# A change to a kernel

A Trainium2 kernel in raw Bass. Each change is traced through the code before it is run; then its result is given, and at the end why.

## The inputs

From the reference program:

~~~python
D_MODEL = 1024
BATCH = 1
SEQ = 256
DEPTH = 2
DEC_BATCH = 8
DEC_SEQ = 1
PAST_LEN = 2048
PAGE_SIZE = 128
D_MIX = D_MODEL
D_CONV = D_MIX // 2
D_LRU = D_MIX - D_CONV
N_LRU_HEADS = 8
LRU_HEAD_DIM = D_LRU // N_LRU_HEADS
SHORT_CONV_W = 3
LRU_CONV_W = 4
LRU_C = 8.0
D_IN = 3 * D_CONV + 2 * D_LRU
N_MEM = 256
N_MEM_HEADS = 4
MEM_HEAD_DIM = D_MODEL // N_MEM_HEADS
D_FF = 2816
N_EXPERTS = 8
TOP_K = 2
D_FF_EXPERT = 1408
N_DENSE = (DEPTH + 1) // 2
N_MOE = DEPTH // 2
EPS = 1e-6
kernel_name = 'hybrid_shortconv_rglru_xattn_moe_step'
~~~

The reference program's inputs, by name, type and shape:

~~~text
x_prompt: float32 [1, 256, 1024]
x_sample: float32 [8, 1, 1024]
state_shortconv: float32 [2, 8, 2, 512]
state_lru_conv: float32 [2, 8, 3, 512]
state_lru_h: float32 [2, 8, 512]
cache_mem_k: float32 [2, 8, 256, 4, 256]
cache_mem_v: float32 [2, 8, 256, 4, 256]
mem_prompt: float32 [1, 256, 1024]
norm_mix: float32 [2, 1024]
w_in: float32 [2, 1024, 2560]
w_short_conv: float32 [2, 3, 512]
w_lru_conv: float32 [2, 4, 512]
b_lru_conv: float32 [2, 512]
w_lru_a: float32 [2, 8, 64, 64]
b_lru_a: float32 [2, 512]
w_lru_x: float32 [2, 8, 64, 64]
b_lru_x: float32 [2, 512]
lru_lambda: float32 [2, 512]
norm_conv_out: float32 [2, 512]
norm_lru_out: float32 [2, 512]
w_mix_out: float32 [2, 1024, 1024]
norm_xattn: float32 [2, 1024]
norm_mem: float32 [2, 1024]
w_q: float32 [2, 1024, 1024]
w_k: float32 [2, 1024, 1024]
w_v: float32 [2, 1024, 1024]
w_o: float32 [2, 1024, 1024]
norm_ffn: float32 [2, 1024]
w_ff_gate: float32 [1, 1024, 2816]
w_ff_up: float32 [1, 1024, 2816]
w_ff_down: float32 [1, 2816, 1024]
w_router: float32 [1, 1024, 8]
w_moe_gate: float32 [1, 8, 1024, 1408]
w_moe_up: float32 [1, 8, 1024, 1408]
w_moe_down: float32 [1, 8, 1408, 1024]
norm_final: float32 [1024]
~~~

## The kernel

This version passes the check below. Parts that the changes do not touch are left out, as marked.

~~~python
import concourse.bass as bass
from concourse import mybir
from contextlib import ExitStack
import numpy as np
D = 1024
KT = D // 128
SEQ, DEC = 256, 8
T = SEQ + DEC
DEPTH = 2
G = 4
NZ = 20
MEM = 256
# ... lines 13 to 15 left out
E, FE = 8, 1408
FET = FE // 128
# ... lines 18 to 36 left out
CAPS = (96, 64)
SLOT0 = (0, CAPS[0])
SLOTS = sum(CAPS)
GRP = CAPS[0] // 32
HALF = 2
UPW, DNQ = FE // 4, D // 4
# ... lines 43 to 48 left out
def moe_rows(u):
    kind, _, j = moe_phase(u)
    return (3 * j, min(3, FET - 3 * j)) if kind == "down" else (2 * j, 2)
# ... lines 52 to 71 left out
def build(nc, x_in, mem_in, pk_in, dense_in, gu_in, down_in, moe_in, lru_in, router_in, cache_in,
# ... lines 73 to 77 left out
    with ctx:
# ... lines 79 to 110 left out
        def at(name, offset, shape, dt=f32):
            size = int(np.prod(shape[1:])) * (2 if dt == bf16 else 4)
            assert offset + size <= AREA * 4, name
            return nc.alloc_sbuf_tensor_at(name, shape, dt, offset=base + offset)
# ... lines 115 to 122 left out
        kts = [at(f"kt{i}", o, [128, KT, MEM]) for i, o in enumerate((24576, 16384))]
        vt = at("vt", 32768, [128, MT, D])
        z = at("z", 40960, [128, NZ, T])
        sq = at("sq", 40960, [128, KT, T])
        xc, rg, ig, av = (at(nm, 62080 + 4224 * i, [128, G, T]) for i, nm in enumerate(("xc", "rg", "ig", "av")))
        th = at("th", 40960, [128, G, T])
        hs = at("hs", 45184, [128, G, T])
        hf = at("hf", 71040, [128, KT, T])
        qt = at("qt", 40960, [128, KT, T])
        sq_d = at("sq_d", 71040, [128, KT, T])
        xq = at("xq", 61696, [128, 2, KT, T], f32r)
        qm = at("qm", 49408, [128, KT, DEC, 32])
        pr = [at(f"pr{i}", 57600 + 2048 * i, [128, 2, MEM]) for i in range(2)]
        ptr = [at(f"ptr{i}", 61696 + 2048 * i, [128, MT, SEQ]) for i in range(2)]
        ptm = at("ptm", 65792, [128, MT, HEADS, DEC, 32])
        ps_s = at("ps_s", 73984, [128, MEM])
        o_s = at("o_s", 75008, [128, D])
        h_hi = at("h_hi", 24576, [128, FFT, T], f32r)
        h_lo = at("h_lo", 47808, [128, FFT, T], f32r)
        sg = [at(f"sg{i}", 71040 + 1056 * i, [128, T]) for i in range(2)]
        hff = [at(f"hff{i}", 73152 + 1056 * i, [128, T]) for i in range(2)]
        dsc = at("dsc", 80512, [128, T])
        xb = at("xb", 49408, [128, 2, KT, T], f32r)
        xb_hi, xb_lo = xb[:, 0], xb[:, 1]
        xs = at("xs", 66304, [128, KT, 2 * DEC], f32r)
        ht = at("ht", 0, [128, 2, 2, D], f32r)
        hts = at("hts", 16384, [128, D], f32r)
# ... lines 150 to 161 stand in the diff
        rw = at("rw", 25600, [128, KT, E])
        iot_i = at("iot_i", 34080, [128, 128], i32)
        wsum = at("wsum", 34592, [128, E])
        top = at("top", 34688, [128, 3, 8])
        topi = at("topi", 34784, [128, 3, 8], u32)
        topf = at("topf", 34880, [128, 3, 8])
        m1 = at("m1", 80576, [128, 3, E])
        m2 = at("m2", 80672, [128, 3, E])
        msk = at("msk", 35168, [128, 3, E], bf16)
        gt = at("gt", 80768, [128, 3, 4])
        tri = at("tri", 35296, [128, 128], bf16)
        one_b = at("one_b", 35552, [128, 128], bf16)
        cnt = at("cnt", 80832, [128, 8])
        valid = at("valid", 35840, [128, 3, E])
        one_8 = at("one_8", 35936, [128, 128], bf16)
        tri_8 = at("tri_8", 36192, [128, 128], bf16)
        rtk = at("rtk", 80864, [128, 3])
        rsk = at("rsk", 80896, [128, 3])
        slot_vs = at("slot_v", 80928, [128, 2, 2, 2])
        strip_vs = at("strip_v", 80960, [128, 2, GRP, 2])
        iot = at("iot", 79488, [128, 128])
        moved = at("moved", 76032, [128, E, E])
        moves = at("moves", 76288, [128, 3, E, E])
        load = at("load", 77056, [128, E])
        loads = at("loads", 77088, [128, E])
        place_u = at("place_u", 77120, [128, E], u32)
# ... lines 188 to 194 left out
        ps = ctx.enter_context(nc.psum_tensor("ps", [128, 8, 512], f32))
# ... lines 196 to 232 left out
        oh_ready, ga_mm, ga_cp, oht_mm, oht_cp, small_mm, small_cp = (sem(n) for n in (
# ... lines 234 to 266 left out
        def gather_bank(g):
            return (2, 5, 6, 7)[g]
# ... lines 269 to 279 left out
        def over_pair(row):
            w = row.shape[-1]
            return row[:].unsqueeze(1).to_broadcast([128, 2, w])
# ... lines 283 to 393 left out
        def _(pool):
# ... lines 395 to 421 left out
            for l in range(DEPTH):
# ... lines 423 to 427 left out
                for m in range(2):
                    for half in range(2):
                        q = slice(64 * half, 64 * half + 64)
# ... lines 431 to 450 left out
                if l == DEPTH - 1:
# ... lines 452 to 459 left out
                    pool.memset(hts[:].bitcast(f32), 0.0).then_inc(consts, 1)
                    pool.memset(sel[:].bitcast(f32), 0.0).then_inc(consts, 1)
# ... lines 462 to 472 left out
                if l:
                    for j in range(4):
# ... lines 475 to 481 left out
                        elif j == 1:
# ... lines 483 to 487 left out
        def _(act):
# ... lines 489 to 495 left out
            def hi_of(off, k, s):
                c, w = halves(k)[s]
                m = 2 * k + s
                act.activation(whi[m % 4][:, 0:w], raw[:, k % RAWS, c:c + w], ACT.Copy).then_inc(hi_done, 1)
# ... lines 500 to 514 left out
            def norm_hi(name, src, dst, ks=range(0, KT, 2)):
                for k in ks:
                    act.wait_ge(n_h, nh_of(name, k + 2))
                    act.activation(dst[:, k:k + 2], src(k), ACT.Copy).then_inc(n_hi, 1)
            def stage_hi(name, dst, k):
                act.activation(dst[:, k], x[:, k], ACT.Copy, scale=stage_gain(name, k)).then_inc(x_h, 1)
            def mem_hi(l, ks):
                for k in ks:
                    c = PK["g_mem"] + k
                    act.activation(m_hi[:, k], memn[:, k], ACT.Copy, scale=pk[:, l, c:c + 1]).then_inc(m_h, 1)
# ... lines 525 to 529 left out
            def attn_hi(l, h):
                act.wait_ge(ov_mm, HEADS * l + h + 1)
                act.activation(a_hi[:, HT * h:HT * h + 2, 0:SEQ], ps[:, 2 + h % 2, :].rearrange(
                    "p (a t) -> p a t", a=2), ACT.Copy).then_inc(at_hi, 1)
# ... lines 534 to 536 left out
            act.activation(whi[0][:, 0:DW // 2], raw[:, 0, 0:DW // 2], ACT.Copy).then_inc(hi_done, 1)
# ... lines 538 to 554 left out
            for l in range(DEPTH):
# ... lines 556 to 568 left out
                def mem_col():
                    act.wait_ge(rc_mm, 1)
                    act.activation(rcol[:], ps[:, 6, 0:4], ACT.Copy).then_inc(rc_cp, 1)
# ... lines 572 to 594 left out
                def short_conv_base():
                    act.wait_ge(cx_done, l + 1)
                    for t in range(G):
                        act.activation(z[:, ZX + t], z[:, ZC + t], ACT.Copy,
# ... lines 599 to 617 left out
                def valued(j, body=None):
                    def run():
# ... lines 620 to 623 left out
                        for t in range(MT):
                            ins = act.activation(vt[:, t, j * 256:j * 256 + 256], ps[:, 2 * (k % 2) + t, 0:256],
                                                 ACT.Copy, scale=rcol[:, 2 * t:2 * t + 1])
# ... lines 627 to 682 left out
                for g in range(2):
                    act.activation(a_hi[:, :, SEQ + 4 * g:SEQ + 4 * g + 4], sample_out(g), ACT.Copy).then_inc(at_hi, 1)
# ... lines 685 to 697 left out
                def token_major(j):
                    c = slice(256 * j, 256 * j + 256)
                    b = (4, 5, 6) if j < 3 else (7, 1, 0)
                    for t in range(2):
                        act.wait_ge(tk_mm, 3 * j + t + 1)
                        act.activation(ht[:, t, :, c], ps[:, b[t], :].rearrange("p (h c) -> p h c", h=2),
                                       ACT.Copy).then_inc(tk_cp, 1)
                    act.wait_ge(tk_mm, 3 * j + 3)
                    act.activation(hts[0:2 * DEC, c], ps[0:2 * DEC, b[2], 0:256], ACT.Copy).then_inc(tk_cp, 1)
# ... lines 707 to 751 left out
            def gathered(n, groups, w):
                for g in groups:
                    act.wait_ge(ga_mm, n * 4 + (g + 1))
                    act.activation(xg[:, 2 * g:2 * g + 2, 0:w], ps[:, gather_bank(g), 0:2 * SLOTS].rearrange(
                        "p (a c) -> p a c", a=2)[:, :, 0:w], ACT.Copy).then_inc(ga_cp, 1)
            act.wait_ge(g_in, 1)
            act.activation(gt[:, :, 1], gt[:, :, 0], ACT.Exp).then_inc(g_exp, 1)
            gathered(0, (0, 1), CAPS[0])
# ... lines 760 to 762 left out
            with act.Fori(0, rounds) as r:
                for p in range(4):
# ... lines 765 to 776 left out
                    def hidden_out(e):
                        for t0, t1, b in ((0, 5, 6), (10, 11, 5)):
                            act.wait_ge(hx_mm, it * 6 + (3 * e + (1 if t0 == 0 else 3)))
                            act.activation(hx[e][:, t0:t1], ps[:, b, 0:(t1 - t0) * CAPS[0]].rearrange(
                                "p (a c) -> p a c", c=CAPS[0])[:, :, 0:CAPS[e]], ACT.Copy).then_inc(hx_cp, 1)
                    def y_hi():
                        act.wait_ge(moe_used, it * PAIR_CHUNKS + 20)
                        b = y_banks(0)[0]
                        act.activation(a_hi[0:CAPS[0], 0:3, 0:DNQ],
                                       ps[0:CAPS[0], b:b + 2, :].rearrange("p b (q c) -> p (b q) c", c=DNQ)[:, 0:3],
                                       ACT.Copy, scale=slot_vs[0:CAPS[0], p % 2, 0, 0:1]).then_inc(y_h, 1)
                    def y_hi_moved():
                        act.wait_ge(y_t, it + 1)
                        act.activation(a_hi[0:CAPS[0], 3, 0:DNQ], yt[0:CAPS[0]], ACT.Copy).then_inc(y_h, 1)
                    def y_hi_halves():
                        act.wait_ge(moe_used, it * PAIR_CHUNKS + 24)
                        b = y_banks(1)[0]
                        for h in range(HALF):
                            q = slice(64 * h, 64 * h + 64)
                            act.activation(a_hi[q, 4 + 2 * h:6 + 2 * h, 0:DNQ],
                                           ps[q, b, :].rearrange("p (q c) -> p q c", c=DNQ), ACT.Copy,
                                           scale=slot_vs[q, p % 2, 1, 0:1]).then_inc(y_h, 1)
                    if p == 0:
                        gathered(it, (2, 3), SLOTS)
                    gate(0)
                    if p == 0:
                        act.wait_ge(small_mm, r + 1)
                        act.activation(xg[:, 0:4, SLOT0[1]:SLOTS], ps[:, 7, 0:4 * CAPS[1]].rearrange("p (k c) -> p k c", k=4),
                                       ACT.Copy).then_inc(small_cp, 1)
                    hidden_out(0)
                    gate(1)
# ... lines 808 to 816 stand in the diff
            for j in range(2):
                act.wait_ge(scat_add, rounds * 32 + (2 * j + 2))
                square(sq_f[:, 2 * j:2 * j + 2], x[:, 2 * j:2 * j + 2])
            for k in range(4, KT):
                act.wait_ge(scat_add, rounds * 32 + (k + 1))
                square(sq_f[:, k], x[:, k])
            act.wait_ge(n_ss, order["fin"] + 1)
            act.activation(rt[:, 0:QT], ps[:, 0, 0:QT], ACT.Sqrt, bias=epsb[:, 0:1], scale=1.0 / D).then_inc(n_rt, 1)
            for k in range(4, KT):
                c = PK["g_fin"] + k
                act.activation(hf[:, k], x[:, k], ACT.Copy, scale=pk[:, 0, c:c + 1]).then_inc(fin_g, 1)
        @block.vector
        def _(dve):
            chain = Chain(dve, dve_c)
            def col(l, name, i):
                c = PK[name] + i
                return pk[:, l, c:c + 1]
            def lo(off, k, s):
                c, w = halves(k)[s]
                m = 2 * k + s
                dve.wait_ge(hi_done, off * 2 + (m + 1))
                dve.tensor_tensor(wlo[m % 4][:, 0:w], raw[:, k % RAWS, c:c + w], whi[m % 4][:, 0:w].bitcast(f32),
                                  ALU.subtract).then_inc(lo_done, 1)
            def banks(k, w):
                b = 2 * (k % 2)
                return ps[:, b:b + 2, 0:w]
            def step(off, k, read, extra=None, first=None, split=True, late=False):
# ... lines 844 to 913 left out
            def keys(l, j, k):
                return dve.tensor_tensor(kts[l][:, 2 * j:2 * j + 2], banks(k, MEM), over_pair(rstm), ALU.mult)
            for l in range(DEPTH):
# ... lines 917 to 996 left out
                def scaled_in(j):
                    return lambda: dve.tensor_tensor(z[:, 2 * j:2 * j + 2, :], banks(IN + j, T), over_pair(rstd), ALU.mult)
# ... lines 999 to 1021 left out
                def add_x(k, j):
                    return dve.tensor_tensor(x[:, 2 * j:2 * j + 2], x[:, 2 * j:2 * j + 2], banks(k, T), ALU.add)
# ... lines 1024 to 1037 left out
                for j in range(4):
                    step(0, Q + j, lambda: dve.scalar_tensor_tensor(
                        out=qt[:, 2 * j:2 * j + 2], in0=banks(Q + j, T), scalar=1.0 / 16, in1=over_pair(rstd),
# ... lines 1041 to 1111 left out
                for j in range(4):
                    if l:
                        beside = None if j == 3 else lambda: stage_lo("ffn1", xb_hi, xb_lo, (2 * j, 2 * j + 1))
                    elif j < 2:
# ... lines 1116 to 1119 left out
                    if l and j == 0:
# ... lines 1121 to 1123 left out
                        dve.tensor_tensor(wr[:, :, 0:E], rw[:], pk[:, 1, c:c + KT].unsqueeze(2).to_broadcast(
                            [128, KT, E]), ALU.mult).then_inc(wr_ready, 1)
                    if l and j == 1:
                        dve.wait_ge(consts, 14)
                        chain(dve.tensor_copy(iot[:], iot_i[:]))
# ... lines 1129 to 1135 left out
                        chain(dve.scalar_tensor_tensor(
                            out=numb[:], in0=iot[:, 0:E].unsqueeze(1).to_broadcast([128, 3, E]), scalar=1.0,
# ... lines 1138 to 1140 left out
                        for t in range(2):
                            chain(dve.tensor_copy(sel[:, t, 0:128], ident[:]))
                        dve.tensor_copy(sel[0:DEC, 2, 0:128], ident[0:DEC]).then_inc(sel_id, 1)
# ... lines 1144 to 1180 left out
            dve.wait_ge(lg_mm, 2)
            chain(dve.tensor_copy(lg[0:64, 0:T], ps[0:64, 7, 0:T]))
            dve.tensor_copy(lg[0:64, T:T + DEC], ps[0:64, 7, SEQ:T]).then_inc(lg_cp, 1)
            stage_lo("ffn1", xb_hi, xb_lo, (6,))
            dve.wait_ge(lt_mm, 1)
            lt = ps[:, 1, 0:3 * E].rearrange("p (i e) -> p i e", e=E)
            for i in range(3):
                chain(dve.max(top[:, i], lt[:, i]))
            chain.wait()
            for i in range(3):
                chain(dve.max_index(topi[:, i], top[:, i], lt[:, i]))
            chain.wait()
            chain(dve.tensor_copy(topf[:], topi[:]))
            chain.wait()
            for c, m in ((0, m1), (1, m2)):
                chain(dve.tensor_tensor(m[:], numb[:], topf[:, :, c:c + 1].to_broadcast([128, 3, E]), ALU.is_equal))
            chain.wait()
            dve.tensor_tensor(msk[:], m1[:], m2[:], ALU.add).then_inc(rk_in, 1)
            stage_lo("ffn1", xb_hi, xb_lo, (7,))
            chain(dve.tensor_tensor(gt[:, :, 2], top[:, :, 1], top[:, :, 0], ALU.subtract))
            dve.wait_ge(rk_mm, 1)
            dve.wait_ge(rk_in, 1)
            chain(dve.scalar_tensor_tensor(out=load[:, 1:E], in0=ps[:, 3, 1:E], scalar=float(E), in1=iot[:, 1:E],
                                           op0=ALU.mult, op1=ALU.add))
            chain(dve.scalar_tensor_tensor(out=rk_e[:], in0=ps[:, 2, 0:3 * E].rearrange("p (i e) -> p i e", i=3),
                                           scalar=1.0, in1=msk[:], op0=ALU.add, op1=ALU.mult))
# ... lines 1207 to 1213 stand in the diff
            for r in (1, 2):
                chain(dve.tensor_scalar(cnt[:, 4 * r - 4:4 * r - 3], ps[:, 3, 0:1], CAPS[0] * r + 0.5, None, ALU.is_gt))
                for e in range(2):
                    chain(dve.tensor_scalar(cnt[:, 4 * r - 3 + e:4 * r - 2 + e], loads[:, 3 * e:3 * e + 1],
                                            E * (CAPS[e] * r + 1) - 0.5, None, ALU.is_gt))
            dve.wait_ge(tok_rt, 2)
            chain(dve.reciprocal(rsk[:, 0:2], rtk[:, 0:2]))
            chain(dve.reciprocal(rsk[0:DEC, 2:3], rtk[0:DEC, 2:3]))
            chain.wait()
            for r in (1, 2):
                chain(dve.tensor_reduce(cnt[:, 4 * r - 1:4 * r], cnt[:, 4 * r - 4:4 * r - 1], AX.X, ALU.max))
            chain(dve.tensor_copy(place[:, 1:4, 0], place_u[:, 0:3]))
            chain(dve.tensor_copy(place[:, :, 1], place_u[:, 3:7]))
            chain(dve.tensor_tensor(gt[:, 0:2, 0], gt[:, 0:2, 2], rsk[:, 0:2], ALU.mult))
            dve.tensor_tensor(gt[0:DEC, 2, 0:1], gt[0:DEC, 2, 2:3], rsk[0:DEC, 2:3], ALU.mult).then_inc(g_in, 1)
            chain.wait()
            chain(dve.scalar_tensor_tensor(out=cnt[:, 0:1], in0=cnt[:, 3:4], scalar=1.0, in1=cnt[:, 7:8], op0=ALU.add,
                                           op1=ALU.add))
            placed = place[:].rearrange("p a e -> p (a e)")
            chain(dve.tensor_tensor(moved[:], placed.unsqueeze(2).to_broadcast([128, E, E]),
                                    iot[:, 0:E].unsqueeze(1).to_broadcast([128, E, E]), ALU.is_equal))
            chain.wait()
            dve.tensor_copy(cnt_i[:, 0:1], cnt[:, 0:1]).then_inc(rounds_known, 1)
            chain(dve.tensor_scalar(cnt_i[:, 1:2], cnt[:, 0:1], 4.0, -1.0, ALU.mult, ALU.add))
            def in_places(dst, src):
                chain(dve.tensor_tensor(moves[:], src.unsqueeze(2).to_broadcast([128, 3, E, E]),
                                        moved[:].unsqueeze(1).to_broadcast([128, 3, E, E]), ALU.mult))
                chain.wait()
                chain(dve.tensor_reduce(dst, moves[:], AX.X, ALU.add))
                chain.wait()
            in_places(rk[:, :, 3], rk_e[:])
            rks = rk[:].rearrange("p i r e -> p i (r e)")
# ... lines 1246 to 1261 stand in the diff
            dve.wait_ge(g_exp, 1)
            chain(dve.tensor_scalar(gt[:, :, 2], gt[:, :, 1], 1.0, None, ALU.add))
            chain(dve.tensor_copy(place_i[:].rearrange("p (r e) -> p r e", e=E), placed.unsqueeze(1).to_broadcast([128, 3, E])))
            chain.wait()
            chain(dve.reciprocal(gt[:, :, 3], gt[:, :, 2]))
            chain.wait()
            chain(dve.tensor_tensor(gt[:, :, 2], gt[:, :, 1], gt[:, :, 3], ALU.mult))
            chain(dve.tensor_tensor(m1[:], m1[:], gt[:, :, 3:4].to_broadcast([128, 3, E]), ALU.mult))
            chain.wait()
            chain(dve.tensor_tensor(m2[:], m2[:], gt[:, :, 2:3].to_broadcast([128, 3, E]), ALU.mult))
            chain.wait()
            dve.tensor_tensor(comb_e[:], m1[:], m2[:], ALU.add).then_inc(route, 1)
            dve.wait_ge(route, 1)
            in_places(comb[:, :, 0:E], comb_e[:])
            dve.wait_ge(sel_id, 1)
            for w, i in ((128, slice(0, 2)), (DEC, slice(2, 3))):
                hi = sel[0:w, i, 128:128 + E]
                chain(dve.tensor_copy(hi, comb[0:w, i, 0:E]))
                chain(dve.tensor_copy(sel[0:w, i, 128 + 2 * E], rsk[0:w, i]))
            chain.wait()
            for w, i in ((128, slice(0, 2)), (DEC, slice(2, 3))):
                hi, lw = sel[0:w, i, 128:128 + E], sel[0:w, i, 128 + E:128 + 2 * E]
                chain(dve.tensor_tensor(lw, comb[0:w, i, 0:E], hi.bitcast(f32), ALU.subtract))
                ins = dve.tensor_tensor(sel[0:w, i, 129 + 2 * E], rsk[0:w, i], sel[0:w, i, 128 + 2 * E].bitcast(f32),
                                        ALU.subtract)
                if w == DEC:
# ... lines 1288 to 1294 left out
            def slot_values(n, pair, banks):
                slot_v, strip_v, turned_in = slot_vs[:, pair % 2], strip_vs[:, pair % 2], oht[:, pair % 2]
                dve.wait_ge(oht_mm, n + 1)
                for u, w in ((0, CAPS[0]), (1, 2 * CAPS[1])):
                    got = ps[0:w, banks[u], 0:3 * SEL].rearrange("p (i c) -> p i c", c=SEL)
                    both = got[:, :, 128:128 + 2 * E].rearrange("p i (h c) -> p i h c", c=E)
                    dve.tensor_reduce(slot_v[0:w, u, 0:1], both[:, :, :, 2 * pair + u:2 * pair + u + 1], AX.XYZ, ALU.add)
# ... lines 1302 to 1304 left out
                dve.tensor_copy(strip_v[0:CAPS[0]], slot_v[0:CAPS[0], 0].unsqueeze(1).to_broadcast([CAPS[0], GRP, 2]))
# ... lines 1306 to 1308 left out
                for u, w in ((0, CAPS[0]), (1, 2 * CAPS[1])):
                    got = ps[0:w, banks[u], 0:3 * SEL].rearrange("p (i c) -> p i c", c=SEL)
# ... lines 1311 to 1314 left out
            with dve.Fori(0, rounds) as r:
                for p in range(4):
                    it = r * 4 + p
                    def hidden(e):
# ... lines 1319 to 1330 left out
                        else:
                            for a in range(HALF):
                                dve.wait_ge(m_silu, it * (GRP + HALF) + (GRP + a + 1))
                                for h in range(HALF):
                                    q, c = slice(64 * h, 64 * h + 64), UPW * (2 * h + a)
# ... lines 1336 to 1339 left out
                    def hidden_out(e):
                        dve.wait_ge(hx_mm, it * 6 + (3 * e + 2))
                        dve.tensor_copy(hx[e][:, 5:10], ps[:, 7, 0:5 * CAPS[0]].rearrange(
                            "p (a c) -> p a c", c=CAPS[0])[:, :, 0:CAPS[e]]).then_inc(hx_cp, 1)
                    def y_move(a):
                        b = y_banks(0)
                        return dve.tensor_scalar(yt[32 * a:32 * a + 32],
                                                 ps[96:128, b[a // 2], DNQ * (a % 2):DNQ * (a % 2) + DNQ],
                                                 strip_v[96:128, a, 0:1], None, ALU.mult)
                    def y_out():
# ... lines 1350 to 1353 left out
                        dve.wait_ge(y_h, it * 4 + 1)
                        dve.scalar_tensor_tensor(
                            out=a_lo[0:96, 0:3, 0:DNQ],
                            in0=ps[0:96, b:b + 2, :].rearrange("p b (q c) -> p (b q) c", c=DNQ)[:, 0:3],
                            scalar=slot_v[0:96, 0, 0:1], in1=a_hi[0:96, 0:3, 0:DNQ].bitcast(f32),
                            op0=ALU.mult, op1=ALU.subtract).then_inc(y_l, 1)
                        y_move(2).then_inc(y_t, 1)
                        dve.wait_ge(y_h, it * 4 + 2)
                        dve.tensor_tensor(a_lo[0:96, 3, 0:DNQ], yt[0:96], a_hi[0:96, 3, 0:DNQ].bitcast(f32),
                                          ALU.subtract).then_inc(y_l, 1)
                    def y_out_halves():
                        b = y_banks(1)[0]
                        for h in range(HALF):
                            q, o = slice(64 * h, 64 * h + 64), slice(64 - 64 * h, 128 - 64 * h)
                            dve.wait_ge(y_h, it * 4 + (3 + h))
                            dve.scalar_tensor_tensor(
                                out=a_hi[o, 4 + 2 * h:6 + 2 * h, 0:DNQ],
                                in0=ps[q, b, :].rearrange("p (q c) -> p q c", c=DNQ), scalar=slot_v[q, 1, 0:1],
                                in1=a_hi[q, 4 + 2 * h:6 + 2 * h, 0:DNQ].bitcast(f32),
                                op0=ALU.mult, op1=ALU.subtract).then_inc(y_l, 1)
                    def scattered(it, last):
                        for f in range(KT):
                            dve.wait_ge(scat_mm, it * 8 + (f + 1))
                            dve.tensor_tensor(x[:, f], x[:, f], ps[:, scatter_bank(f, last), 0:T], ALU.add)\
                                .then_inc(scat_add, 1)
                    slot_v, strip_v = slot_vs[:, p % 2], strip_vs[:, p % 2]
                    if p:
# ... lines 1381 to 1389 stand in the diff
                        slot_values(it + 1, p + 1, (6, 7))
                    hidden(1)
                    hidden_out(1)
                    y_out()
                    y_out_halves()
                scattered(r * 4 + 3, True)
            dve.wait_ge(n_rt, order["fin"] + 1)
            dve.reciprocal(rstd[:, 0:QT], rt[:, 0:QT]).then_inc(fin_r, 1)
            dve.wait_ge(fin_spread, 1)
            for k in range(4):
                dve.scalar_tensor_tensor(out=hf[:, k].rearrange("p (g c) -> p g c", c=QT),
                                         in0=x[:, k].rearrange("p (g c) -> p g c", c=QT), scalar=col(0, "g_fin", k),
                                         in1=ps[:, 4:8, 0:QT], op0=ALU.mult, op1=ALU.mult).then_inc(n_h, 1)
            for k in (4, 6):
                dve.wait_ge(fin_g, k - 2)
                both = hf[:, k:k + 2].rearrange("p k (g c) -> p k g c", c=QT)
                dve.tensor_tensor(both, both, ps[:, 4:8, 0:QT].unsqueeze(1).to_broadcast([128, 2, 4, QT]),
                                  ALU.mult).then_inc(n_h, 2)
        @block.tensor
        def _(pe):
            def mm3(out, w_hi, w_lo, m_hi_, m_lo_, first, last):
                pe.matmul(out, w_hi, m_hi_, start=first, stop=False)
                pe.matmul(out, w_hi, m_lo_, start=False, stop=False)
                return pe.matmul(out, w_lo, m_hi_, start=False, stop=last)
            def chunk(off, k, body):
                if not isinstance(off, int) or k >= 2:
                    pe.wait_ge(evac, off + (k - 1))
# ... lines 1417 to 1452 left out
            def values(k, s):
                h = (2 * k + s) % 4
                for t in range(MT):
                    for i in range(4 * s, 4 * s + 4):
                        m = slice(t * 128, t * 128 + 128)
                        w = slice((i - 4 * s) * 256, (i - 4 * s) * 256 + 256)
# ... lines 1459 to 1492 left out
            def token_major(j):
# ... lines 1494 to 1496 left out
                elif j < 3:
                    pe.wait_ge(tk_cp, 3 * j)
                b = token_banks(j)
                for t in range(2):
                    c = slice(128 * t, 128 * t + 128)
                    for part, src in enumerate((xb_hi, xb_lo)):
                        for a in range(2):
                            last = pe.transpose(ps[:, b[t], 256 * part + 128 * a:256 * part + 128 * a + 128],
# ... lines 1505 to 1688 left out
                    folded_sum("ffn0", sq)
                    first_chunk(GU0, stage_in("ffn0"), a_hi, a_lo, T)
                    chunks(GU0 + 1, 20, by_a)
                    chunk(0, GU0 + 21, by_a)
                    for j in range(8):
                        chunk(0, DOWN0 + j, down)
            logits(3)
            for i in range(3):
                pe.matmul(ps[:, 2, 0:128], ident[:], ones[:], start=True, stop=True)
            pe.wait_ge(lg_cp, 1)
            pe.wait_ge(wr_ready, 2)
            for i in range(3):
                last = pe.matmul(ps[:, 1, i * E:(i + 1) * E], lg[0:64, 128 * i:128 * i + 128], wsum[0:64], start=True,
                                 stop=True)
            last.then_inc(lt_mm, 1)
            token_major(2)
            pe.wait_ge(n_fold, FOLDED.index("ffn1") + 1)
            for i, (c0, w) in enumerate(TT):
                last = pe.matmul(ps[0:w, 0, 2 * i:2 * i + 2], sq[:, 0, c0:c0 + w], ones[:, 0:2], start=True, stop=True)
            last.then_inc(tok_ss, 1)
            pe.wait_ge(rk_in, 1)
            for i in range(3):
                for j in range(i + 1):
                    below = (tri_8 if i == 2 else tri) if j == i else one_b
                    pe.matmul(ps[:, 2, i * E:(i + 1) * E], below[:], msk[:, j], start=j == 0, stop=j == i)
            for j in range(3):
# ... lines 1715 to 1728 stand in the diff
                for k in range(4):
                    f = slice(k * 128, k * 128 + 128)
# ... lines 1731 to 1744 stand in the diff
            pe.wait_ge(tk_cp, 9)
            gather_group(0)
            gather_group(1)
            pe.wait_ge(rounds_known, 1)
            rounds = pe.value_load(cnt_i[0:1, 0:1], min_val=1, max_val=3)
            with pe.Fori(0, rounds) as r:
                for p in range(4):
                    it = r * 4 + p
                    def moe_chunk(u):
# ... lines 1754 to 1760 stand in the diff
                            pe.wait_ge(scat_add, it * 8 + 8)
                        elif u == 8:
                            pe.wait_ge(m_silu, it * (GRP + HALF) + GRP)
                            if p == 0:
                                pe.wait_ge(small_cp, r + 1)
                        elif u == 12:
                            pe.wait_ge(hm_done, it * 2 + 1)
                            pe.wait_ge(hx_cp, it * 6 + 3)
                        elif u == 16:
                            pe.wait_ge(m_silu, it * (GRP + HALF) + (GRP + HALF))
                        elif u == 20:
                            if p < 3:
                                pe.wait_ge(oht_cp, it * 2 + 4)
                            pe.wait_ge(hm_done, it * 2 + 2)
                            pe.wait_ge(hx_cp, it * 6 + 6)
                        pe.wait_ge(moe_full[u % MOE_SLOTS], it * 48 + 16 * (u // MOE_SLOTS + 1))
                        w = moe_slot(u % MOE_SLOTS)
                        k0, count = moe_rows(u)
                        span, n, depth = (D, DNQ, FET) if kind == "down" else (FE, UPW, KT)
                        for i in range(count):
                            k = k0 + i
                            for a in range((GRP, HALF)[e]):
                                for g in range(4):
                                    if e == 0:
                                        t, c = (32 * g, n * a) if g < GRP else (32 * a, n * GRP)
                                    else:
                                        t, c = 32 * (g % 2), n * (2 * (g // 2) + a)
                                    c += i * span
                                    q = slice(32 * g, 32 * g + 32)
                                    if kind == "down":
                                        out = ps[q, y_banks(e)[a // 2], n * (a % 2):n * (a % 2) + n]
# ... lines 1792 to 1798 stand in the diff
                        last.then_inc(moe_used, 1)
                    def turn(e):
                        pe.wait_ge(hm_done, it * 2 + (e + 1))
                        pe.wait_ge(oht_cp, it * 2 + (2 if e == 0 or p == 3 else 4))
                        for t0, t1, b in ((0, 5, 6), (5, 10, 7), (10, 11, 5)):
                            for f in range(t0, t1):
                                w = CAPS[0]
                                last = pe.transpose(ps[:, b, (f - t0) * w:(f - t0) * w + w],
                                                    hm[0:w, f * 128:f * 128 + 128], ident[0:w, 0:w])
                            last.then_inc(hx_mm, 1)
                    def scatter_large(f, bank, turned_in):
                        w = slice((f % 2) * 128, (f % 2) * 128 + 128)
                        for j, part in enumerate((a_hi, a_lo)):
                            pe.matmul(ps[:, bank, 0:T], y_part(part, 0, f // 2)[0:96, w], turned_in[0:96, 0], start=j == 0,
                                      stop=False)
                    def scatter_small(f, bank, turned_in):
                        w = slice((f % 2) * 128, (f % 2) * 128 + 128)
# ... lines 1816 to 1822 stand in the diff
                                pe.wait_ge(scat_add, it * 8 + (f + 5))
                            scatter_large(f, scatter_bank(f, False), oht[:, p % 2])
                            scatter_small(f, scatter_bank(f, False), oht[:, p % 2])
                    def scatter_end(it, p):
                        pe.wait_ge(y_l, it * 4 + 2)
                        for f in range(7):
                            if f == 2:
                                pe.wait_ge(ga_cp, it * 4 + 6)
                            scatter_large(f, scatter_bank(f, True), oht[:, p % 2])
                        for f in range(KT):
                            if f == 0:
                                pe.wait_ge(y_l, it * 4 + 3)
                            elif f == 4:
                                pe.wait_ge(y_l, it * 4 + 4)
                            elif f == 7:
                                scatter_large(f, scatter_bank(f, True), oht[:, p % 2])
                            scatter_small(f, scatter_bank(f, True), oht[:, p % 2])
                    for u in range(PAIR_CHUNKS):
                        if p == 0 and u == 0:
                            pe.wait_ge(scat_add, it * 8 + 8)
                            pe.wait_ge(tk_cp, 12)
                        moe_chunk(u)
                        if p == 0 and u == 0:
                            pe.wait_ge(oh_ready, it + 2)
                        if p == 0 and u < 2:
# ... lines 1848 to 1854 stand in the diff
                            scatter(r * 4 + (p - 1), p - 1)
                        if u == 9:
# ... lines 1857 to 1868 stand in the diff
                            gather_group(1)
                scatter_end(r * 4 + 3, 3)
            pe.wait_ge(n_rt, order["fin"])
            for k in range(KT):
                pe.wait_ge(n_sq, sq_of("fin", k // 2 + 1 if k < 4 else k - 1))
                for g in range(4):
                    last = pe.matmul(ps[32 * g:32 * g + 32, 0, 0:QT], ones[:, 0:32], sq_f[:, k, QT * g:QT * g + QT],
                                     start=k == 0, stop=k == KT - 1, skip_group_check=True)
            last.then_inc(n_ss, 1)
            pe.wait_ge(shared, 1)
            pe.wait_ge(fin_r, 1)
            for g in range(4):
                q = slice(32 * g, 32 * g + 32)
                last = pe.matmul(ps[:, 4 + g, 0:QT], share[q], rstd[q, 0:QT], start=True, stop=True)
            last.then_inc(fin_spread, 1)
def kernel(**inputs):
    import concourse.bacc as bacc
    from concourse.bass_utils import run_bass_kernel_spmd as run
    a = {k: np.asarray(v) for k, v in inputs.items()}
    c = np.ascontiguousarray
    def rows(w, k):
        return w.reshape(*w.shape[:-2], k, 128, w.shape[-1]).swapaxes(-3, -2)
    def dense(w):
        n = w.shape[1] // 256
        return rows(w, KT).reshape(128, KT, n, 256).transpose(2, 0, 1, 3).reshape(n, 128, DW)
    def slabs(w):
        return dense(w).reshape(-1, 128, KT, 2, 128).swapaxes(2, 3).reshape(-1, 128, DW)
# ... lines 1896 to 1920 left out
    mats = [rows(a[k][0], n) for k, n in (("w_moe_gate", KT), ("w_moe_up", KT), ("w_moe_down", FET))]
    moe = np.zeros((E, 12, 128, CW), np.float32)
    for u in (*range(8), *range(16, 20)):
        k0, count = moe_rows(u)
        part = mats[moe_chunk_of(u) // 4][:, :, k0:k0 + count]
        moe[:, moe_chunk_of(u), :, 0:moe_width(u)] = part.reshape(E, 128, moe_width(u))
# ... lines 1927 to 1945 left out
    def part(name, n):
        return s[:, OC[name]:OC[name] + n]
    return (c(y[None, 0:SEQ]), c(y[SEQ:T, None]), c(part("p_sc", 2)[:, None]), c(part("p_lc", 3)[:, None]),
            c(part("p_h", 1)), c(k_mem), c(v_mem),
            c(part("s_sc", 16).reshape(DEPTH, 2, DEC, 512).swapaxes(1, 2)),
            c(part("s_lc", 24).reshape(DEPTH, 3, DEC, 512).swapaxes(1, 2)), c(part("s_h", 8)))
~~~

## The check

Each version is built for the chip and then run in the instruction-level simulator with its race detector on. The run must end, and the outputs must be finite and agree with the reference within bounds. A version can fail by a data race, a semaphore race, a deadlock, NaN or inf, wrong values, a read of memory that it has not written, or a refusal by the build. The simulator fills memory that was never written with NaN and refuses most reads of bytes that still belong to an earlier tile.

## Change 1, to the kernel above

~~~diff
--- before.py
+++ after.py
@@ -150,12 +150,13 @@
         sel = at("sel", 20480, [128, 3, SEL], f32r)
         wr = at("wr", 24576, [128, KT, 32])
         xg = at("xg", 24576, [128, KT, SLOTS])
-        oh = at("oh", 38656, [128, 3, SLOTS + CAPS[1]], f32r)
-        oht = at("oht", 41984, [128, 2, 2, T], f32r)
+        oh = at("oh", 38656, [128, 3, 2, SLOTS + CAPS[1]], f32r)
+        oht = at("oht", 44032, [128, 2, 2, T], f32r)
         sgm = at("sgm", 30720, [128, GRP, UPW])
         hm = at("hm", 48960, [128, FE])
-        hx = [at(f"hx{e}", 63040 + 4224 * e, [128, FET, CAPS[e]]) for e in range(2)]
-        yt = at("yt", 71488, [128, DNQ])
+        hx = [at(f"hx{e}", 68992 + 4224 * e, [128, FET, CAPS[e]]) for e in range(2)]
+        xg_two = at("xg_two", 54592, [128, KT, 2 * SLOTS])
+        yt = at("yt", 22272, [128, DNQ])
         sq_f = at("sq_f", 54592, [128, KT, T])
         lg = at("lg", 36448, [128, 3 * 128])
         numb = at("numb", 37984, [128, 3, E])
@@ -808,9 +809,13 @@
                     hidden_out(1)
                     y_hi()
                     y_hi_moved()
-                    if p < 3:
+                    if p == 0:
+                        for f in range(KT):
+                            act.wait_ge(ga_mm, it * 4 + (f + 5))
+                            act.activation(xg_two[:, f], ps[:, gather_bank(f % 4), 0:2 * SLOTS], ACT.Copy).then_inc(ga_cp, 1)
+                    elif p == 2:
                         gathered(it + 1, range(4), SLOTS)
-                    else:
+                    elif p == 3:
                         gathered(it + 1, (0, 1), CAPS[0])
                     y_hi_halves()
             load_table(ACT.Sqrt)
@@ -1207,7 +1212,7 @@
             chain.wait()
             chain(dve.max(loads[:], load[:]))
             dve.scalar_tensor_tensor(
-                out=oh[:, :, 0:CAPS[0]], in0=iot[:, 0:CAPS[0]].unsqueeze(1).to_broadcast([128, 3, CAPS[0]]), scalar=1.0,
+                out=oh[:, :, 0, 0:CAPS[0]], in0=iot[:, 0:CAPS[0]].unsqueeze(1).to_broadcast([128, 3, CAPS[0]]), scalar=1.0,
                 in1=rk_e[:, :, 0:1].to_broadcast([128, 3, CAPS[0]]), op0=ALU.add, op1=ALU.is_equal).then_inc(oh_ready, 1)
             chain.wait()
             chain(dve.max_index(place_u[:], loads[:], load[:]))
@@ -1246,16 +1251,16 @@
             def round_ranks(r):
                 for e in range(2):
                     chain(dve.tensor_scalar(rk[:, :, r, e:E:2], rk[:, :, 3, e:E:2], -1.0 - CAPS[e] * r, None, ALU.add))
-            def one_hot(n, e):
+            def one_hot(n, e, pair=0):
                 c = slice(2 * n + e, 2 * n + e + 1) if isinstance(n, int) else bass.ds(n * 2 + e, 1)
                 w, copies = CAPS[e], e + 1
                 return dve.tensor_tensor(
-                    oh[:, :, SLOT0[e]:SLOT0[e] + w * copies].rearrange("p i (h c) -> p i h c", c=w),
+                    oh[:, :, pair % 2, SLOT0[e]:SLOT0[e] + w * copies].rearrange("p i (h c) -> p i h c", c=w),
                     iot[:, 0:w].unsqueeze(1).unsqueeze(1).to_broadcast([128, 3, copies, w]),
                     rks[:, :, c].unsqueeze(3).to_broadcast([128, 3, copies, w]), ALU.is_equal)
-            def one_hots(n):
-                one_hot(n, 0)
-                one_hot(n, 1).then_inc(oh_ready, 1)
+            def one_hots(n, pair):
+                one_hot(n, 0, pair)
+                one_hot(n, 1, pair).then_inc(oh_ready, 1)
             chain(dve.tensor_scalar(rk[:, :, 0], rk[:, :, 3], -1.0, None, ALU.add))
             chain.wait()
             one_hot(0, 1).then_inc(oh_ready, 1)
@@ -1381,9 +1386,11 @@
                         scattered(r * 4 + (p - 1), False)
                     else:
                         slot_values(it, 0, (3, 4))
+                        one_hots(it + 1, 1)
                         dve.wait_ge(small_mm, r + 1)
-                    dve.wait_ge(ga_mm, it * 4 + 4)
-                    one_hots(it + 1)
+                    if p != 1:
+                        dve.wait_ge(ga_mm, it * 4 + 4)
+                        one_hots(it + (2 if p == 0 else 1), (p + 2 if p == 0 else p + 1) % 4)
                     hidden(0)
                     hidden_out(0)
                     if p < 3:
@@ -1715,14 +1722,14 @@
                 last = pe.matmul(ps[:, 3, 0:E], (one_8 if j == 2 else one_b)[:], msk[:, j], start=j == 0, stop=j == 2)
             last.then_inc(rk_mm, 1)
             token_major(3)
-            def gather_group(g, w=CAPS[0]):
+            def gather_group(g, w=CAPS[0], pair=0):
                 for a in range(2):
                     f = slice((2 * g + a) * 128, (2 * g + a) * 128 + 128)
                     out = ps[:, gather_bank(g), a * SLOTS:a * SLOTS + w]
                     for part in range(2):
                         for i in range(2):
-                            pe.matmul(out, ht[:, i, part, f], oh[:, i, 0:w], start=i == 0 and part == 0, stop=False)
-                    last = pe.matmul(out, hts[:, f], oh[:, 2, 0:w], start=False, stop=True)
+                            pe.matmul(out, ht[:, i, part, f], oh[:, i, pair % 2, 0:w], start=i == 0 and part == 0, stop=False)
+                    last = pe.matmul(out, hts[:, f], oh[:, 2, pair % 2, 0:w], start=False, stop=True)
                 last.then_inc(ga_mm, 1)
             def gather_small():
                 w, c = CAPS[1], SLOT0[1]
@@ -1731,14 +1738,21 @@
                     out = ps[:, 7, k * w:k * w + w]
                     for part in range(2):
                         for i in range(2):
-                            pe.matmul(out, ht[:, i, part, f], oh[:, i, c:c + w], start=i == 0 and part == 0, stop=False)
-                    last = pe.matmul(out, hts[:, f], oh[:, 2, c:c + w], start=False, stop=True)
+                            pe.matmul(out, ht[:, i, part, f], oh[:, i, 0, c:c + w], start=i == 0 and part == 0, stop=False)
+                    last = pe.matmul(out, hts[:, f], oh[:, 2, 0, c:c + w], start=False, stop=True)
                 last.then_inc(small_mm, 1)
-            def slots(banks):
+            def gather_two(k):
+                f = slice(k * 128, k * 128 + 128)
+                out = ps[:, gather_bank(k % 4), 0:2 * SLOTS].rearrange("p (h c) -> p h c", h=2)
+                for part in range(2):
+                    for i in range(2):
+                        pe.matmul(out, ht[:, i, part, f], oh[:, i, :, 0:SLOTS], start=i == 0 and part == 0, stop=False)
+                pe.matmul(out, hts[:, f], oh[:, 2, :, 0:SLOTS], start=False, stop=True).then_inc(ga_mm, 1)
+            def slots(banks, pair):
                 for u, w in ((0, CAPS[0]), (1, 2 * CAPS[1])):
                     for i in range(3):
                         last = pe.matmul(ps[0:w, banks[u], i * SEL:i * SEL + SEL],
-                                         oh[:, i, SLOT0[u]:SLOT0[u] + w], sel[:, i], start=i == 0, stop=i == 2,
+                                         oh[:, i, pair % 2, SLOT0[u]:SLOT0[u] + w], sel[:, i], start=i == 0, stop=i == 2,
                                          skip_group_check=True)
                 last.then_inc(oht_mm, 1)
             pe.wait_ge(oh_ready, 1)
@@ -1754,7 +1768,9 @@
                         kind, e, j = moe_phase(u)
                         if u == 0 and p:
                             pe.wait_ge(y_l, r * 16 + (4 * p - 2))
-                        if u < 4:
+                        if u < 4 and p == 1:
+                            pe.wait_ge(ga_cp, it * 4 + max(5, 2 * u + 2))
+                        elif u < 4:
                             pe.wait_ge(ga_cp, it * 4 + (u + 1))
                         elif u == 4:
                             pe.wait_ge(oht_cp, it * 2 + 2)
@@ -1792,7 +1808,8 @@
                                         tokens = hx[e][:, k, t:t + 32]
                                     else:
                                         out = ps[q, a + (GRP if kind == "up" else 0), 0:n]
-                                        tokens = xg[:, k, SLOT0[e] + t:SLOT0[e] + t + 32]
+                                        c0 = (0, SLOTS, 0, 0)[p] + SLOT0[e] + t
+                                        tokens = (xg, xg_two, xg_two, xg)[p][:, k, c0:c0 + 32]
                                     last = pe.matmul(out, tokens, w[:, c:c + n],
                                                      start=k == 0 and (kind != "down" or a != 1), stop=k == depth - 1,
                                                      skip_group_check=True)
@@ -1816,7 +1833,7 @@
                         pe.matmul(ps[:, bank, 0:T], y_part(a_hi, 1, f // 2)[:, w], turned_in[:, 1], start=False,
                                   stop=True).then_inc(scat_mm, 1)
                     def scatter(it, p):
-                        pe.wait_ge(ga_cp, it * 4 + 7)
+                        pe.wait_ge(ga_cp, it * 4 + (12 if p == 0 else 7))
                         pe.wait_ge(y_l, it * 4 + 4)
                         for f in range(KT):
                             if f >= 4:
@@ -1848,7 +1865,7 @@
                             gather_group(u + 2, SLOTS)
                         if p == 0 and u == 2:
                             pe.wait_ge(comb_ready, 1)
-                            slots((3, 4))
+                            slots((3, 4), 0)
                         if p == 0 and u == 6:
                             gather_small()
                         if p and u == 1:
@@ -1857,12 +1874,19 @@
                             turn(0)
                         if u == 12 and p < 3:
                             pe.wait_ge(oh_ready, it + 3)
-                            slots((6, 7))
+                            slots((6, 7), p + 1)
                         if u == 17:
                             turn(1)
-                        if u == 20 and p < 3:
+                        if p == 0 and u in (20, 21):
+                            if u == 20:
+                                pe.wait_ge(oh_ready, it + 4)
+                            for f in range(4 * (u - 20), 4 * (u - 20) + 4):
+                                if u == 21:
+                                    pe.wait_ge(ga_cp, it * 4 + (f + 1))
+                                gather_two(f)
+                        if u == 20 and p == 2:
                             for g in range(4):
-                                gather_group(g, SLOTS)
+                                gather_group(g, SLOTS, 3)
                         if u == 20 and p == 3:
                             pe.wait_ge(oh_ready, it + 3)
                             gather_group(0)
~~~

### Trace

1. Hunks in order.
 - Layout: `oh` gains a dimension of 2; `oht`, `hx` and `yt` move; `xg_two` is new.
 - ACT: at p=0, eight copies into `xg_two`; at p=2, a gather copy into `xg`; at p=3 as before.
 - DVE: the first `oh` write, `one_hot` and `one_hots` take a pair; at p=0 two `one_hots`, at p=1 none.
 - PE: `gather_group`, `gather_small` and `slots` index the half; `gather_two` is new on banks 2,5,6,7.
 - PE: `ga_cp` waits for p=1, token source by p, scatter wait 12, `slots` pairs, gathers at u=20/21.

2. Bytes.
 - `oh`: 3*2*224*4 = 5376, so 38656..44032. `oht`: 4224, so 44032..48256, below `hm` at 48960.
 - `hm` ends at 54592. `xg_two`: 8*320*4 = 10240, so 54592..64832.
 - `hx[0]` is 68992..73216 and `hx[1]` 73216..76032, exactly where `moved` begins.
 - `yt` is 22272..23296. `sel` starts at 20480, and its last used column is 129+16 = 145; with SEL 146 it ends at 22232. SEL itself is left out, but up to 149 fits.
 - Small tiles declared in the left-out lines (`rk`, `comb`, `place`) cannot be placed from what is printed. No printed live neighbour overlaps.

3. Does the first `oh` write hit live `sq`? The stride per i is now 1792 bytes, so the i=2 row lands at 42240..42624, inside `sq[:,1]` (42016..43072). PE reads `sq[:,0]` for `tok_ss` after waiting `n_fold`, and only later increments `rk_mm`; DVE has `dve.wait_ge(rk_mm, 1)` before the write. The Trainium skill states that matmuls complete in program order, so the fold and the `sq[:,0]` reads are finished. `oht` and the second half of `oh` come later still. Closed.

4. Other aliases. `xg_two` covers `xb` (49408..66304), whose last printed readers are the PE transposes of `token_major`. ACT writes `xg_two` after `ga_mm` values that PE posts later, so it is ordered. `sq_f` shares 54592: its writes wait for the last `scat_add`, after all reads of `xg_two`. `hx` now overlaps `hf` (71040..79488). ACT writes `hf` after `n_ss`, a PE increment behind every down matmul, and DVE writes it after `fin_spread`. `yt` lies in `kts[1]`, whose attention use precedes `hts` and `sel` in the same region.

5. `oh_ready` counts. Before the loop it is 2. Round r adds: p=0 gives 4r+3 and 4r+4, p=1 none, p=2 gives 4r+5, p=3 gives 4r+6. PE waits: p=0 u=0 it+2 = 4r+2; u=12 it+3 = 4r+3; u=20 it+4 = 4r+4; p=1 u=12 = 4r+4; p=2 u=12 = 4r+5; p=3 u=20 = 4r+6. Each names the write it needs. All increments come from DVE in order, so no other increment can stand in.

6. Is a half of `oh` overwritten while read?
 - p=0, half 1 (pair 1): previous readers are pair 3's `slots` and gather at p=2 of the last round; `slot_values` first waits for this round's `oht_mm`, later on PE.
 - p=0, half 0 (pair 2): pair 0's readers are the groups, `slots` and `gather_small`; DVE has waited `oht_mm`, `small_mm` r+1 and `ga_mm` 16r+4.
 - p=2, half 1 (pair 3): `ga_mm` it*4+4 = 16r+12 covers all eight `gather_two`, and pair 1's `slots` precede them.
 - p=3, half 0: waits 16r+16, after `slots((6, 7), 2)` at p=1.
 The wait removed at p=1 guarded a write that no longer occurs there.

7. `ga_mm` counts. Entering the round it is 16r+2; u=0,1 reach 16r+4; `gather_two` reaches 16r+12; p=2 reaches 16r+16; p=3 reaches 16r+18 = 16(r+1)+2. ACT waits `it * 4 + (f + 5)` = 16r+5..12, then `gathered(it+1)` at p=2 waits 13..16, and at p=3 17,18. All match, in the first and last round alike.

8. `ga_cp` counts are the same series. At p=1, it*4 = 16r+4, so `max(5, 2u+2)` gives 16r+9, 9, 10, 12. Chunk u needs k=2u and 2u+1, whose copies are 16r+6, 8, 10, 12. The 9 looks odd at u=0: bank 2 is a gate bank, and f=4, the second user of bank 2, is copied at 16r+9. So it is needed and present. Banks 5,6,7 are reused only after 12. `scatter` with p=0 waits 16r+12; for p=1 the 16r+11 is already met, since u=3 of p=1 waited for 12; for p=2 it is 16r+15 as before. `scatter_end` waits 16r+18.

9. Bank reuse within `gather_two`. f=4 writes bank 2, whose f=0 copy posts 16r+5; the wait is `it * 4 + (f + 1)` = 16r+5. f=5,6,7 wait 6,7,8 for banks 5,6,7. At u=20, banks 5,6,7 are free through `hx_cp` it*6+6 and `oht_cp`. Down chunks 21..23 use `y_banks(1)`, which the earlier four-bank gather at the same u also avoided while it was in use.

10. Deadlock? PE at u=21 needs ACT copies that follow `y_hi` (`moe_used` 20, posted by u=19) and `y_hi_moved` (`y_t`). DVE's `y_out` needs `y_h` and earlier `hx_mm`, `oht_mm`, none behind u=21. ACT copies f=4..7 wait on matmuls that need only copies f=0..3. `y_hi_halves` comes last, and PE at u=21..23 does not wait for it. No cycle.

11. Are the halves swapped? `gather_two` takes `oh[:, i, :, 0:SLOTS]`, so columns 0..159 come from half 0 (pair 2) and 160..319 from half 1 (pair 1). `c0 = (0, SLOTS, 0, 0)[p]` reads 160 at p=1 and 0 at p=2. Correct. p=3 reads `xg`, filled from half 1 with `gather_group(g, SLOTS, 3)`; p=0 of the next round uses the default half 0, written with pair 0.

12. Legality. The output is 320 fp32 = 1280 bytes in one bank; the moving operand [128,2,160] has the matching shape; one start covers both halves. ACT reads PSUM and writes fp32 SBUF, contiguous. `one_hot` stays at four dimensions. Rank columns for it+2 reach 8r+5, within the round's row.

13. `xg` reuse: p=2's copies overwrite `xg`, last read at p=0, before those `ga_mm` increments. `xg_two` is rewritten in the next round after p=2's reads, again behind PE's `ga_mm`.

14. Weighing. The riskiest new access is the read of `xg_two` and the write of bank 2 at p=1 u=0, closed by `it * 4 + max(5, 2 * u + 2)`; next is the reversed half order, closed by the `c0` tuple. What remains is tile placement in left-out lines. The forecast is that the version passes.

Verdict before the run: it passes the check (chance of passing: 86 in 100).

### Result

The version passed the check. It also gave the right result on a Trainium2 chip.

## Why change 1 passed

A near version failed with a data race:

~~~text
PsumBankConflict: PSUM bank conflict (core 0): PE WRITE(ps) and the earlier Activation READ(ps) both use PSUM bank 2, partitions 0-31, and nothing orders them: the earlier instruction is Activation instruction #464 and engine PE is only synchronized with Activation instructions through #463.
Prior Instruction I-2038 : ACT Activation wait:S[gather_mm]>=R[Activation_tmp_2035] out=[dt.float32@xg_two_110_set+1280:[[2560, 128], [1, 320]]] in=[dt.float32@ps_set+1024:[[4096, 128], [1, 320]], 0, 1, 0] func=ActivationFunctionType.Copy  update:S[gather_copied]++1
[cut]
~~~

From that version to this one:

~~~diff
--- before.py
+++ after.py
@@ -1770,5 +1770,5 @@
                             pe.wait_ge(y_l, r * 16 + (4 * p - 2))
                         if u < 4 and p == 1:
-                            pe.wait_ge(ga_cp, it * 4 + (2 * u + 2))
+                            pe.wait_ge(ga_cp, it * 4 + max(5, 2 * u + 2))
                         elif u < 4:
                             pe.wait_ge(ga_cp, it * 4 + (u + 1))
~~~

The easiest place to break is PSUM bank 2 when pair 1 begins. At p == 0 `gather_two(4)` writes `gather_bank(0)`, bank 2, and ACT copies it to `xg_two[:, 4]`, posting `ga_cp` 16r+9. At p == 1, u == 0 the gate matmuls write banks 0 to 2 (`GRP` is 3), so PE must first know that this copy has ended. `act.activation` and the matmul share no other printed wait there.

The data alone needs less: chunk 0 reads f = 0 and 1, copied at 16r+6. The near version's `it * 4 + (2 * u + 2)` waits for exactly that. PE had already waited for 16r+8 at u == 21 through `ga_cp, it * 4 + (f + 1)`.

The message fits. `xg_two_110_set+1280` is f = 4 (4 × 320) and `ps_set+1024` is bank 2. Instruction #464 is the f = 4 copy, and "synchronized ... through #463" is the f = 3 copy. The PE write is not named; likely it is the a == 2 gate matmul at u == 0.

`max(5, 2 * u + 2)` gives 16r+9, 9, 10, 12, covering both the data and the bank. The rule comes from the message and from the Trainium skill's PSUM page: two engines on one bank and quadrant must be ordered. The near version on a chip: not run.

The trace in hindsight. Step 8 decided it: it asked why the odd 9 stands at u = 0 and found bank 2, the same pair as in the near version's message.

Step 4 is false in "its writes wait for the last `scat_add`": the first `square` into `sq_f` waits for `rounds * 32 + 2`, and only k = 7 waits for `rounds * 32 + 8`. The finding survives, since all reads of `xg_two` come before that scatter's matmuls on PE.

Step 9 covers banks 5, 6 and 7 at u == 20 but not the f = 0 write to bank 2. It also leans on `y_banks`, whose lines are left out, and on the earlier gather. Step 2 left the placement of unprinted tiles open. The pass settles both for the simulator; for the chip there is only the one right result.

To carry over. When a gather moves to a new buffer and reuses a PSUM bank for a second group, check the next matmul that writes this bank against the last copy out of it, not only against the copies whose data that matmul reads.
